# A change to a kernel

A Trainium2 kernel in raw Bass for eight cores. Each change is traced through the code before it is run; then its result is given, and at the end why.

## The inputs

From the reference program:

~~~python
D_MODEL = 1024
BATCH = 4
SEQ = 4096
DEPTH = 1
N_META = 16
CONV_WIDTH = D_MODEL
CONV_KERNEL = 31
POOL_WIDTH = D_MODEL
POOL_WINDOWS = (2, 4, 8, 16)
N_POOL_GROUPS = len(POOL_WINDOWS)
POOL_GROUP_DIM = POOL_WIDTH // N_POOL_GROUPS
N_BRANCHES = 2
D_FF = int(math.ceil(8 * D_MODEL / 3 / 256) * 256)
D_IN = 2 * CONV_WIDTH + POOL_WIDTH + N_BRANCHES * D_MODEL
RMS_EPS = 1e-6
LN_EPS = 1e-5
kernel_name = "hybrid_conv_pool_gated_encoder_block"
def setup_inputs(seed: int = 0) -> dict:
    key = jax.random.key(seed)
    ks = jax.random.split(key, 24)
    f32 = jnp.float32
    L, D = DEPTH, D_MODEL
    def nrm(k, shape, fan_in):
        return jax.random.normal(k, shape, f32) * (fan_in ** -0.5)
    def gain(k, shape):
        return 1.0 + 0.05 * jax.random.normal(k, shape, f32)
    return {
        "x": jax.random.normal(ks[0], (BATCH, SEQ, D), f32),
        "meta_tokens": jax.random.normal(ks[1], (N_META, D), f32),
        "g_mix": gain(ks[2], (L, D)),
        "w_in": nrm(ks[3], (L, D, D_IN), D),
        "b_gate": 0.02 * jax.random.normal(ks[4], (L, N_BRANCHES * D), f32),
        "w_dw": nrm(ks[5], (L, CONV_KERNEL, CONV_WIDTH), CONV_KERNEL),
        "b_dw": 0.02 * jax.random.normal(ks[6], (L, CONV_WIDTH), f32),
        "ln_g": gain(ks[7], (L, CONV_WIDTH)),
        "ln_b": 0.02 * jax.random.normal(ks[8], (L, CONV_WIDTH), f32),
        "w_conv_out": nrm(ks[9], (L, CONV_WIDTH, D), CONV_WIDTH),
        "w_pool": nrm(ks[10], (L, N_POOL_GROUPS, POOL_GROUP_DIM, POOL_GROUP_DIM), POOL_GROUP_DIM),
        "pool_scale": gain(ks[11], (L, POOL_WIDTH)),
        "w_pool_out": nrm(ks[12], (L, POOL_WIDTH, D), POOL_WIDTH),
        "w_o": nrm(ks[13], (L, D, D), D),
        "g_ffn": gain(ks[14], (L, D)),
        "w_ffn_gate": nrm(ks[15], (L, D, D_FF), D),
        "w_ffn_up": nrm(ks[16], (L, D, D_FF), D),
        "w_ffn_down": nrm(ks[17], (L, D_FF, D), D_FF),
        "g_final": gain(ks[18], (D,)),
    }
~~~

## The kernel

This version passes the check below. Parts that the changes do not touch are left out, as marked.

~~~python
import numpy as np
import ml_dtypes
import concourse.bass as bass
import concourse.mybir as mybir
from concourse.bass_utils import run_bass_kernel_spmd
F32 = mybir.dt.float32
BF16 = mybir.dt.bfloat16
ALU = mybir.AluOpType
AF = mybir.ActivationFunctionType
D = 1024
KC = 8
SEQ = 4096
BATCH = 4
NMETA = 16
DFF = 2816
NFC = DFF // 128
NCORES = 8
TOK = 2048
TT = 1024
NT = TOK // TT
NB = 2
HALO = 16
HALF = (TOK + 2 * HALO) // 2
HW = 528
XROWS = TOK + 2 * HALO
WINS = (2, 4, 8, 16)
RMS_EPS = 1e-6
LN_EPS = 1e-5
RING = 16
UNIT = 1024
REPN = 7 * HW + 524
ROWT = 104
NROW = XROWS // ROWT
BLK = 416
NBLK = XROWS // BLK
PC_BGA, PC_BGB, PC_LNG, PC_LNB, PC_PSC, PC_BDW, PC_EPS = 0, 8, 16, 32, 48, 56, 72
PC_COLS = 73
P1_STEPS = """
v3 v3 p6 v3 x2 v3 x2 v3 x2 k0
v4 x2 v4 x2 v4 p7 v4 x2 k1
v4 x2 v5 x2 v5 x2 v5 x2 p4 k2
v5 x2 v5 x2 v6 x4 p5 k3
v6 x2 v6 x2 v6 x2 v6 x2 k4
v7 v7 p2 x1 v7 x2 k5
v7 x2 v7 x1 k6
p3 x3 c7 x3 S1 e7 p0/ T p0/ S2 x2 S3 x2 n0 n1 p1 n2 n3 x4 M n4 n5 n6 n7
""".split()
NSG = 4
PE_VT = (6, 7)
def schedule():
    st = [("gain",), ("chain", 0, 0), ("chain", 0, 1), ("prod", 0, 0)]
    def row(n):
        if n + 2 < NROW:
            st.append(("chain", 0, n + 2))
        st.append(("ut", 0, n))
        if n + 1 < NROW:
            st.append(("prod", 0, n + 1))
    for n in range(4):
        row(n)
    for b in range(NBLK):
        for c, more in ((0, (4,)), (1, (5,)), (2, (6, 7))):
            st.append(("vg", 0, c, b))
            for d in more:
                if 4 * b + d < NROW:
                    row(4 * b + d)
    st += [("vgdone", 0, c) for c in range(3)] + [("upark", 0)]
    blocks, due = {}, []
    def pools(c, k):
        for _ in range(k):
            b = blocks[c] = blocks.get(c, -1) + 1
            st.append(("pool", 0, c, b))
        if b == NBLK - 1:
            due.extend(("pass", 0, c, half, j) for half in range(2) for j in range(c // 2 + 2))
    for s in P1_STEPS:
        k = int(s[1:2] or 0) if s not in ("T", "M") else 0
        if s[0] == "v":
            b = blocks[s] = blocks.get(s, -1) + 1
            st.append(("vg", 0, k, b))
            if b == NBLK - 1:
                st.append(("vgdone", 0, k))
        elif s[0] == "p":
            pools(k, NBLK if len(s) == 2 else 2 if k not in blocks else 3)
        elif s[0] == "x":
            st.extend(due[:k])
            del due[:k]
        elif s[0] == "k":
            st += [("conv", 0, k, 0), ("conv", 0, k, 1)]
        elif s == "M":
            st += [("merge", 0, g) for g in range(4)]
        else:
            st += [{"c": ("conv", 0, k, 0), "e": ("conv", 0, k, 1), "S": ("S%d" % k, 0), "T": ("stats", 0), "n": ("norm", 0, k)}[s[0]]]
    assert not due
    st.append(("S1", 1))
    pairs = [(c, b) for c in range(KC) for b in range(NB)]
    for i in range(NT):
        st += [("gates", i) + p for p in pairs[:NSG]]
        if i == 0:
            st += [("stats", 1), ("S2", 1), ("S3", 1), ("aload", 0, 0), ("aload", 0, 1), ("spark", 1)]
        st += [("po", i) + p for p in pairs[:2]]
        for n, p in enumerate(pairs):
            st.append(("co", i) + p)
            if n + NSG < 16:
                st.append(("gates", i) + pairs[n + NSG])
            if n + 2 < 16:
                st.append(("po", i) + pairs[n + 2])
            if n == 9:
                st += [("xres", i, t) for t in range(3)]
        for s in range(8):
            st.append(("wo", i, s))
            if s:
                st.append(("vchain", i, s - 1))
            if s:
                st.append(("vprod", i, s - 1))
        st += [("vchain", i, 7), ("wodone", i), ("ffn", i, 0, 0), ("ffn", i, 1, 0), ("vt", i, 6), ("vprod", i, 7), ("vt", i, 7),
               ("ffn", i, 0, 1), ("ffn", i, 1, 1)]
        nxt = i + 1 < NT
        if nxt:
            st += [("uload", i + 1), ("sload", 1), ("dload", 1, 0), ("dload", 1, 1)]
        for f in range(2, NFC):
            st += [("ffn", i, f, 0), ("ffn", i, f, 1)]
            if nxt and f % 2 == 1 and f < 19:
                c = (f - 3) // 2
                st.append(("norm", 1, c))
                if c + 2 < KC:
                    st.append(("dload", 1, c + 2))
# ... lines 126 to 130 left out
STEPS = schedule()
def units_of(st):
    k, a = st[0], st[1:]
    if k == "vg":
        return [f"gate{a[1]}", f"val{a[1]}"]
    if k == "co":
        return [f"co{a[1]}"]
    if k == "wo":
        return [f"wo{c}" for c in range(KC)]
    if k == "ffn":
        return [f"fg{a[1]}", f"fu{a[1]}"]
    if k == "down":
        return [f"fd{a[1]}_{t}" for t in range(NFC // 2)]
    names = {"pool": ("pool",), "conv": ("cw",), "gates": ("gA", "gB"), "merge": ("pw", "qw")}.get(k, ())
    return [f"{n}{a[1]}" for n in names]
# ... lines 146 to 172 left out
GROUPS = [g for st in STEPS for g in groups_of(st)]
G = {key: n for n, (key, _) in enumerate(GROUPS)}
ORD = {}
for _key, _stream in GROUPS:
    ORD[_key] = 1 + sum(s == _stream for _, s in GROUPS[:G[_key]])
SEQ_U = []
FREE = {}
# ... lines 180 to 186 left out
TAKE = {k: li for li, k in enumerate(SEQ_U)}
UNITS = list(dict.fromkeys(n for _, n in SEQ_U))
NU = len(UNITS)
SLOW = {(i, f"fd0_{t}"): (NFC // 2) * i + t + 1 for i in range(NT) for t in range(NFC // 2)}
LAST_USE = {}
for _n, _st in enumerate(STEPS):
    for _u in units_of(_st):
        LAST_USE[_st[1], _u] = _n
NORMS = []
SQUARES = []
# ... lines 197 to 208 left out
NI = {k: n for n, k in enumerate(NORMS)}
SI = {k: n for n, k in enumerate(SQUARES)}
VROWS = [k for k in NORMS if k[0] == "v"]
UB = {k: n % 3 for n, k in enumerate(VROWS)}
BY_PE = {k for k in VROWS if k[2] in PE_VT}
TR = {k: 16 * sum(x not in BY_PE and UB[x] == UB[k] for x in VROWS[:n + 1]) for n, k in enumerate(VROWS)}
VG = [st[1:] for st in STEPS if st[0] == "vg"]
POOLS = list(dict.fromkeys(st[2] for st in STEPS if st[0] == "pool"))
PO_N = {c: n for n, c in enumerate(POOLS)}
PASSES = {c: 2 * sum(x // 2 + 1 for x in POOLS[:n]) for n, c in enumerate(POOLS)}
AT = (0, 1, 2, 0, 1, 0, 1, 0)
AT_N = [sum(AT[x] == AT[c] for x in range(c + 1)) for c in range(KC)]
CV = [st[2:] for st in STEPS if st[0] == "conv"]
SUMS = [cv for cv in CV if cv[0]]
XUSES = (3, 3, 2)
def sg_before(a):
    n = VG.index(a)
    return max(0, n - 1)
def build_nc():
    nc = bass.Bass("TRN2", target_bir_lowering=False)
    xe = nc.dram_tensor("xe", [XROWS, D], F32, kind="ExternalInput")
    wst = nc.dram_tensor("wst", [NU, 128, UNIT], F32, kind="ExternalInput")
    wpt_d = nc.dram_tensor("wpt", [128, 4 * 512], F32, kind="ExternalInput")
    pc_d = nc.dram_tensor("pc", [128, PC_COLS], F32, kind="ExternalInput")
    gb_d = nc.dram_tensor("gb", [128, 3 * D], F32, kind="ExternalInput")
    id_d = nc.dram_tensor("ident", [128, 128], BF16, kind="ExternalInput")
    sel_d = nc.dram_tensor("sel", [128, 128], F32, kind="ExternalInput")
    ic_d = nc.dram_tensor("invc", [128, 32], F32, kind="ExternalInput")
    a_d = nc.dram_tensor("a_scr", [NT * KC, 2, 128, HW], BF16, kind="Internal")
    u_d = nc.dram_tensor("u_scr", [128, KC, NB, 512], BF16, kind="Internal")
    m_d = nc.dram_tensor("m_scr", [KC, 128, NB * 512], BF16, kind="Internal")
    n_d = nc.dram_tensor("n_scr", [NT * KC, 128, 1024], BF16, kind="Internal")
    c_d = nc.dram_tensor("c_scr", [KC, 128, 1024], F32, kind="Internal")
    s_d = nc.dram_tensor("s_scr", [2, 128, 512], F32, kind="Internal")
    gm_d = nc.dram_tensor("gm", [1, D], F32, kind="ExternalInput")
    out_d = nc.dram_tensor("out", [TOK, D], F32, kind="ExternalOutput")
    base0 = (nc.sbuf_base + 63) // 64 * 64
    top = nc.sbuf_top
    def alloc_at(name, shape, dt, off):
        return nc.alloc_sbuf_tensor_at(name, list(shape), dt, offset=off)
    class Area:
        def __init__(self, start, end):
            self.cur = start
            self.end = end
        def get(self, name, shape, dt):
            size = int(np.prod(shape[1:])) * mybir.dt.size(dt)
            off = self.cur
            self.cur += (size + 63) // 64 * 64
            assert self.cur <= self.end, (name, self.cur, self.end)
            return alloc_at(name, shape, dt, off)
        def hole(self, size):
            off = self.cur
            self.cur += size
            assert self.cur <= self.end, (size, self.cur, self.end)
            return Area(off, off + size)
# ... lines 264 to 271 left out
    stats = fix.get("stats", [128, len(NORMS), 4], F32)
# ... lines 273 to 291 left out
    x0 = [alloc_at(f"x0_{s}", [128, D], F32, r_d.cur + 4 * D * s) for s in range(8)]
# ... lines 293 to 298 left out
    rep = [r_rep.get(f"rep{i}", [128, 8 * HW], BF16) for i in range(2)]
# ... lines 300 to 320 left out
    sq = r_s.get("sq", [128, 2, 512], F32)
# ... lines 322 to 324 left out
    mean = r_n.get("mean", [128, 512], F32)
    rstd = r_n.get("rstd", [128, 512], F32)
# ... lines 327 to 334 left out
    psum = [nc.alloc_psum_tensor(f"ps{i}", [128, 512], F32) for i in range(8)]
    def bank(key):
        return psum[G[key] % 8]
    def sem(name):
        return nc.alloc_semaphore(name)
    s_mm, s_dt = sem("s_mm"), sem("s_dt")
    s_ev = {name: sem("s_" + name) for name in dict.fromkeys(x for _, x in GROUPS)}
    s_sq, s_me, s_rs, s_nrm = sem("s_sq"), sem("s_me"), sem("s_rs"), sem("s_nrm")
    s_cq, s_acc, s_sum = sem("s_cq"), sem("s_acc"), sem("s_sum")
    s_pass, s_edge, s_m2T, s_mB = (sem("s_" + x) for x in ("pass", "edge", "m2T", "mB"))
    s_const, s_wps = sem("s_const"), sem("s_wps")
    s_mean, s_root, s_rstd, s_sub, s_mul, s_swish = (sem("s_" + x) for x in ("mean", "root", "rstd", "sub", "mul", "swish"))
    s_mg = sem("s_mg")
    d_sp, d_sl = sem("d_sp"), sem("d_sl")
    d_cp = [sem(f"d_cp{i}") for i in range(2)]
    d_cl = [sem(f"d_cl{i}") for i in range(2)]
    d_gm = sem("d_gm")
# ... lines 352 to 356 left out
    d_x0 = [sem(f"d_x0{i}") for i in range(8)]
    d_out = [sem(f"d_out{i}") for i in range(8)]
    d_as = [[sem(f"d_as{i}{b}") for b in range(3)] for i in range(NT)]
    d_rep = [sem(f"d_rep{i}") for i in range(2)]
    d_n = [[sem(f"d_n{i}{c}") for c in range(KC)] for i in range(NT)]
    d_act = [sem(f"d_act{o}") for o in range(2)]
    d_up, d_ub, d_m2 = sem("d_up"), sem("d_ub"), sem("d_m2")
    d_mp = [sem(f"d_mp{i}") for i in range(2)]
    d_tr = [sem(f"d_tr{i}") for i in range(3)]
    def wt(i, name):
        return ring[TAKE[i, name] % RING]
    def pcc(col, c):
        return pc[:, col + c:col + c + 1]
    def conv_out(c, hf):
        return dB[c % 2] if hf else d_sb[:, c, :, :]
    def ln_in(i, c):
        return (lb[c % 2][:], lbh[c % 2][:]) if i else (d_sb[:, c, :, :], ash[:, c, :, :])
    def added(c, hf):
        return 2 * (SUMS.index((c, hf)) + 1)
    def stat(key):
        n = NI[key]
        return [stats[:, n, k:k + 1] for k in range(4)]
    def norm_rows(key):
        return ROWT if key[0] == "u" else 128
    def tensor_program(e):
        def begin(key):
            g = G[key]
            if g >= 8:
                before, stream = GROUPS[g - 8]
                e.wait_ge(s_ev[stream], ORD[before])
            return psum[g % 8]
        def have(i, name):
            li = TAKE[i, name]
            e.wait_ge(d_w[li % RING], 16 * (li // RING + 1))
            return ring[li % RING]
        def mm8(out, w, rhs_of):
            for k in range(KC):
                m = e.matmul(out, lhsT=w[:, k * 128:(k + 1) * 128], rhs=rhs_of(k), start=(k == 0), stop=(k == KC - 1))
            return m
        u2 = uT[:].rearrange("p k a m -> p k (a m)")
        for st in STEPS:
# ... lines 398 to 410 left out
            elif kind == "vg":
                c, b = st[2], st[3]
                e.wait_ge(s_ev["ut"], 4 * b + 4)
                for name in ("gate", "val"):
                    w = have(i, f"{name}{c}")
                    o = begin((name,) + st[1:])
                    mm8(o[:, 0:BLK], w, lambda k: u2[:, k, b * BLK:(b + 1) * BLK]).then_inc(s_mm, 1)
            elif kind == "gain":
                e.wait_ge(s_const, 2)
                e.wait_ge(d_gm, 16)
                for h in range(2):
# ... lines 422 to 425 left out
                w = have(i, f"pool{c}")
                o = begin(st)
                mm8(o[:, 0:BLK], w, lambda k: u2[:, k, b * BLK:(b + 1) * BLK]).then_inc(s_mm, 1)
            elif kind == "conv":
                c, n = st[2], st[3]
                w = have(i, f"cw{c}")
                e.wait_ge(d_rep[n], 32 * (c + 1))
                for r in range(2):
                    o = begin(("conv", i, c, n, r))
                    for q in range(4):
                        for j in range(4):
                            g = 4 * r + j
                            m = e.matmul(o[32 * j:32 * j + 32, :], lhsT=w[:, (4 * g + q) * 32:(4 * g + q) * 32 + 32],
# ... lines 439 to 509 left out
            elif kind == "down":
                h, q = st[2], st[3]
                if h == 0:
                    e.wait_ge(s_ev["fT"], ORD["fu", i, NFC - 1, q])
                tiles = range(4 * q, 4 * q + 4)
                def part(s, o, t):
                    w = have(i, f"fd{h}_{t}") if q == 0 and s == 0 else wt(i, f"fd{h}_{t}")
                    for j in range(2):
                        m = e.matmul(o[:], lhsT=fT[:, 2 * t + j, s * 128:(s + 1) * 128], rhs=w[:, j * 512:(j + 1) * 512],
                                     start=(t == 0 and j == 0), stop=(t == NFC // 2 - 1 and j == 1))
                    return m
# ... lines 521 to 535 left out
    def scalar_program(e):
        def square(key, src, n, acc, scratch):
            if SI[key] > 0:
                e.wait_ge(s_sq, SI[key])
            e.activation(out=scratch, in_=src, func=AF.Square, scale=1.0 / 32.0, accum_out=acc[0:n, :]).then_inc(s_sq, 1)
        for st in STEPS:
            kind, i = st[0], st[1] if len(st) > 1 else 0
            if kind == "gain":
                for h in range(2):
                    e.wait_ge(s_mm, G["gain", h] + 1)
                    e.activation(out=gb[:, 0, h * 512:(h + 1) * 512], in_=bank(("gain", h))[:], func=AF.Copy).then_inc(s_ev["gain"], 1)
            elif kind == "chain":
                idx = st[2]
                e.wait_ge(d_x0[idx % 8], 16 * (idx // 8 + 1))
                square(("u", i, idx), x0[idx % 8][0:ROWT, :], ROWT, stat(("u", i, idx))[0], sqj0[0:ROWT, :])
            elif kind == "upark":
                e.wait_ge(d_wpt, 16)
                e.wait_ge(d_pc, 16)
                for g in range(4):
                    for ee in range(2):
                        x = e.activation(out=wps[:, g, ee * 256:ee * 256 + 256], in_=wpt[:, g, ee * 256:ee * 256 + 256],
                                         func=AF.Copy, scale=pcc(PC_PSC, 2 * g + ee))
                    x.then_inc(s_wps, 1)
                e.activation(out=hbg[:], in_=pc[:, PC_BGA:PC_BGA + 16], func=AF.Copy, scale=0.5).then_inc(s_wps, 1)
            elif kind == "vchain":
                s = st[2]
                e.wait_ge(s_ev["wo"], ORD["wo", i, s, 1])
                square(("v", i, s), h1[s][:], 128, stat(("v", i, s))[0], sqj[:])
            elif kind in ("ut", "vt"):
# ... lines 565 to 568 left out
                src3 = bank(st).bitcast(BF16)[:].rearrange("p (k c) -> p k c", k=KC)[:, :, 0:n]
                e.activation(out=dst[:, :, c0:c0 + n], in_=src3, func=AF.Copy).then_inc(s_ev[kind], 1)
            elif kind == "vg":
                key = ("gate",) + st[1:]
# ... lines 573 to 575 left out
                e.activation(out=sg[VG.index(st[1:]) % 2][:], in_=bank(key)[:, 0:BLK], func=AF.Tanh,
                             scale=0.5).then_inc(s_ev["sg"], 1)
            elif kind == "pool":
                c, b = st[2], st[3]
# ... lines 580 to 583 left out
                e.wait_ge(s_mm, G[st] + 1)
                e.activation(out=p2[:, b * BLK:(b + 1) * BLK], in_=bank(st)[:, 0:BLK], func=AF.Copy).then_inc(s_ev["psb"], 1)
            elif kind == "conv":
                c, hf = st[2], st[3]
# ... lines 588 to 593 left out
                for r in range(2):
                    key = ("conv", i, c, hf, r)
                    e.wait_ge(s_mm, G[key] + 1)
                    e.activation(out=conv_out(c, hf)[:, r, :], in_=bank(key)[:], func=AF.Identity, bias=pcc(PC_BDW, 2 * c + r),
                                 scale=0.5).then_inc(s_ev["dv"], 1)
                if c == 0:
                    dst = acc_qB if hf else acc_q
# ... lines 601 to 604 left out
                e.wait_ge(s_ev["dv"], ORD["conv", i, c, hf, 1])
                e.activation(out=dst[:], in_=conv_out(c, hf)[:] if hf else conv_out(c, hf), func=AF.Square).then_inc(s_cq, 1)
            elif kind == "merge":
                g = st[2]
                for k2 in range(2):
                    for h in range(2):
                        key = ("merge", i, g, k2, h)
                        e.wait_ge(s_mm, G[key] + 1)
                        e.activation(out=wm[:, 2 * g + k2, h * 512:(h + 1) * 512], in_=bank(key)[:],
                                     func=AF.Copy).then_inc(s_ev["wm"], 1)
            elif kind == "stats":
                key = ("st", i, 0)
                e.wait_ge(s_acc, added(KC - 1, i))
                if i:
                    e.wait_ge(s_mul, KC)
                e.wait_ge(s_mm, G[key] + 1)
                e.activation(out=mean[:], in_=bank(key)[:], func=AF.Copy, scale=1.0 / D).then_inc(s_mean, 1)
                e.activation(out=rstd[:], in_=bank(key)[:], func=AF.Square, scale=1.0 / D).then_inc(s_ev["msq"], 1)
            elif kind == "S2":
                e.wait_ge(s_ev["var"], i + 1)
                e.activation(out=rstd[:], in_=rstd[:], func=AF.Sqrt, bias=pcc(PC_EPS, 0), scale=1.0).then_inc(s_root, 1)
            elif kind == "norm":
                c = st[2]
                e.wait_ge(s_mul, KC * i + c + 1)
                src, dst = ln_in(i, c)
                for r in range(2):
                    e.activation(out=dst[:, r, 0:512], in_=src[:, r, :], func=AF.Silu, bias=pcc(PC_LNB, 2 * c + r),
                                 scale=pcc(PC_LNG, 2 * c + r)).then_inc(s_swish, 1)
            elif kind == "gates":
                c, b = st[2], st[3]
                n = 2 * c + b
                if n == 0:
                    e.wait_ge(s_wps, 5)
                    if i == 0:
                        e.wait_ge(s_ev["aT"], len(VG))
                        for half in range(2):
                            for k in range(2):
                                e.wait_ge(d_as[half][k], 16 * AT.count(k))
                        for k in range(2):
                            e.wait_ge(d_mp[k], 64)
                    else:
                        e.wait_ge(s_ev["fT"], ORD["fu", i - 1, NFC - 1, 1])
                if n >= NSG:
                    e.wait_ge(s_mg, 16 * i + n - NSG + 1)
                for ab in range(2):
                    key = ("g",) + st[1:] + (ab,)
                    e.wait_ge(s_mm, G[key] + 1)
                    e.activation(out=(sgA, sgB)[ab][n % NSG][:], in_=bank(key)[:], func=AF.Tanh,
                                 bias=hbg[:, 8 * ab + c:8 * ab + c + 1], scale=0.5).then_inc(s_ev["gt"], 1)
            elif kind == "ffn":
                key = ("fg",) + st[1:]
# ... lines 656 to 658 left out
                e.wait_ge(s_mm, G[key] + 1)
                e.activation(out=sgf[(n - 1) % 3][:], in_=bank(key)[:], func=AF.Silu).then_inc(s_ev["sgf"], 1)
            elif kind == "down":
                h, q = st[2], st[3]
# ... lines 663 to 665 left out
    def vector_program(e):
        def mean_eps(key):
            n = norm_rows(key)
            ms, rs, me, _ = stat(key)
            e.wait_ge(s_sq, SI[key] + 1)
            e.tensor_scalar(out=me[0:n, :], in0=ms[0:n, :], scalar1=RMS_EPS, scalar2=None, op0=ALU.add).then_inc(s_me, 1)
        def product(key, src, dst, n, g_ap):
            rs = stat(key)[1]
            e.wait_ge(s_rs, NI[key] + 1)
            return e.scalar_tensor_tensor(out=dst, in0=src, scalar=rs[0:n, :], in1=g_ap, op0=ALU.mult, op1=ALU.mult)
        for st in STEPS:
# ... lines 677 to 679 left out
            elif kind == "prod":
                idx = st[2]
                if idx == 0:
                    e.wait_ge(s_ev["gain"], 2)
                e.wait_ge(d_x0[idx % 8], 16 * (idx // 8 + 1))
                if idx >= 4:
                    e.wait_ge(s_mm, G["ut", 0, idx - 4] + 1)
                product(("u", i, idx), x0[idx % 8][0:ROWT, :], ub0[idx % 4][0:ROWT, :], ROWT, gb[0:ROWT, 0, :]).then_inc(s_nrm, 1)
            elif kind == "vchain":
                mean_eps(("v", i, st[2]))
# ... lines 690 to 725 left out
            elif kind == "pass":
# ... lines 727 to 755 left out
                else:
# ... lines 757 to 762 left out
                    if n >= 2:
                        e.wait_ge(d_mp[n % 2], 16 * (n // 2))
                    e.scalar_tensor_tensor(out=mb[n % 2][:], in0=sums, scalar=1.0 / w, in1=psb[:, :, 520:1032],
                                           op0=ALU.mult, op1=ALU.subtract).then_inc(s_edge, 1)
# ... lines 767 to 774 left out
                e.wait_ge(s_acc, added(KC - 1, i))
                for acc in (acc_sB, acc_qB) if i else (acc_s, acc_q):
                    e.tensor_tensor(out=acc[:, 0, :], in0=acc[:, 0, :], in1=acc[:, 1, :], op=ALU.add).then_inc(s_sum, 1)
            elif kind == "S2":
                e.wait_ge(s_ev["msq"], i + 1)
                e.wait_ge(s_mm, G["st", i, 1] + 1)
                e.scalar_tensor_tensor(out=rstd[:], in0=bank(("st", i, 1))[:], scalar=1.0 / D, in1=rstd[:],
                                       op0=ALU.mult, op1=ALU.subtract).then_inc(s_ev["var"], 1)
            elif kind == "S3":
                e.wait_ge(s_root, i + 1)
                e.reciprocal(out=rstd[:], in_=rstd[:]).then_inc(s_rstd, 1)
            elif kind == "norm":
                c = st[2]
                n = KC * i + c + 1
                mn, rs = (meanB, rstdB) if i else (mean, rstd)
                if i:
                    if c == 0:
                        e.wait_ge(d_sl, 32)
                    e.wait_ge(d_cl[c % 2], 16 * (c // 2 + 1))
                elif c == 0:
                    e.wait_ge(s_mean, 1)
                    e.wait_ge(s_rstd, 1)
                    e.wait_ge(s_cq, CV.index((KC - 1, 0)) + 1)
                t = ln_in(i, c)[0]
                e.tensor_tensor(out=t, in0=t, in1=mn[:].unsqueeze(1).to_broadcast([128, 2, 512]), op=ALU.subtract).then_inc(s_sub, 1)
                e.wait_ge(s_sub, n)
                e.tensor_tensor(out=t, in0=t, in1=rs[:].unsqueeze(1).to_broadcast([128, 2, 512]), op=ALU.mult).then_inc(s_mul, 1)
            elif kind == "po":
                n = 2 * st[2] + st[3]
                t = sgB[n % NSG][:]
                e.wait_ge(s_ev["gt"], ORD[("g",) + st[1:] + (1,)])
                e.wait_ge(s_mm, G[st] + 1)
                e.scalar_tensor_tensor(out=t, in0=t, scalar=1.0, in1=bank(st)[:], op0=ALU.add, op1=ALU.mult).then_inc(s_ev["po"], 1)
            elif kind == "co":
                c, b = st[2], st[3]
# ... lines 810 to 813 left out
                e.scalar_tensor_tensor(out=ta, in0=ta, scalar=1.0, in1=bank(st)[:], op0=ALU.add,
                                       op1=ALU.mult).then_inc(s_ev["co"], 1)
                e.wait_ge(s_ev["po"], ORD[("po",) + st[1:]])
                e.wait_ge(s_ev["co"], ORD[st])
                e.tensor_tensor(out=mT[i][:, c, b * 512:(b + 1) * 512], in0=ta, in1=tb, op=ALU.add).then_inc(s_mg, 1)
# ... lines 819 to 829 left out
                    e.wait_ge(s_mm, G[key] + 1)
                    e.scalar_tensor_tensor(out=h1[s][:, hs], in0=bank(key)[:], scalar=0.5, in1=xt[i][s % 3][:, hs],
                                           op0=ALU.mult, op1=ALU.add).then_inc(s_ev["wo"], 1)
            elif kind == "ffn":
                f, b = st[2], st[3]
                key = ("fu",) + st[1:]
                e.wait_ge(s_ev["sgf"], ORD[("fg",) + st[1:]])
                e.wait_ge(s_mm, G[key] + 1)
                e.tensor_tensor(out=fT[:, f, b * 512:(b + 1) * 512], in0=bank(key)[:], in1=sgf[(ORD[key] - 1) % 3][:],
                                op=ALU.mult).then_inc(s_ev["fT"], 1)
            elif kind == "down":
                h, q = st[2], st[3]
                tiles = range(4 * q, 4 * q + 4)
                def add(s):
                    ho = h1[s][:, h * 512:(h + 1) * 512]
                    key = ("down", i, h, s)
                    if h == 0:
                        e.wait_ge(s_sq, SI["v", i, s] + 1)
                        e.wait_ge(s_nrm, NI["v", i, s] + 1)
                    e.wait_ge(s_mm, G[key] + 1)
                    e.tensor_tensor(out=ho, in0=bank(key)[:], in1=ho, op=ALU.add).then_inc(s_ev["dn"], 1)
                def both(s):
                    ms, _, me, mt = stat(("f", i, s))
                    e.wait_ge(s_sq, SI["f", i, s, 1] + 1)
                    e.scalar_tensor_tensor(out=me, in0=ms, scalar=RMS_EPS, in1=mt, op0=ALU.add, op1=ALU.add).then_inc(s_me, 1)
                def last(s):
                    if i == 0 and s == 0:
                        e.wait_ge(d_gb[2], 16)
                    for p in range(2):
                        ho = h1[s][:, p * 512:(p + 1) * 512]
                        x = product(("f", i, s), ho, ho, 128, gb[:, 0, p * 512:(p + 1) * 512])
                        x.then_inc(s_nrm if p else s_fp, 1)
# ... lines 862 to 876 left out
    def gpsimd_program(e):
        todo = [0]
        def weights(k):
            for li in range(todo[0], min(todo[0] + k, len(SEQ_U))):
                if li >= RING:
                    before = SEQ_U[li - RING]
                    if before in SLOW and not before[1].endswith(f"_{NFC // 2 - 1}"):
                        e.wait_ge(s_dt, SLOW[before] - before[0])
                    else:
                        e.wait_ge(s_mm, FREE[before])
                e.dma_start(out=ring[li % RING][:], in_=wst.ap()[UNITS.index(SEQ_U[li][1])]).then_inc(d_w[li % RING], 16)
            todo[0] = min(todo[0] + k, len(SEQ_U))
        def power(key):
            n = norm_rows(key)
            _, rs, me, _ = stat(key)
            e.wait_ge(s_me, NI[key] + 1)
            e.tensor_tensor(out=rs[0:n, :], in0=me[0:n, :], in1=nhalf[0:n, 0:1], op=ALU.pow).then_inc(s_rs, 1)
        e.memset(ones[:], 1.0).then_inc(s_const, 1)
        e.memset(nhalf[:], -0.5).then_inc(s_const, 1)
        weights(2)
        e.wait_ge(s_const, 2)
        for n, st in enumerate(STEPS):
            kind, i = st[0], st[1] if len(st) > 1 else 0
            if kind == "chain":
                power(("u", i, st[2]))
                if st[2] in (0, 2, 6, 9, 12, 15, 18):
                    weights(2)
            elif kind == "vchain":
                power(("v", i, st[2]))
            elif kind == "down" and st[2] == 1:
                for s in range(4 * st[3], 4 * st[3] + 4):
                    power(("f", i, s))
            weights(sum(LAST_USE[st[1], u] == n for u in units_of(st)))
    def sync_program(e):
        def x_load(idx):
            if idx >= 8:
                e.wait_ge(s_nrm, NI["u", 0, idx - 8] + 1)
            if idx >= 4:
                e.wait_ge(d_x0[(idx - 4) % 8], 16 * ((idx - 4) // 8 + 1))
            r = ROWT * idx
            src = bass.AP(xe, (r // HALF + 2 * (r % HALF)) * D, [[2 * D, ROWT], [1, D]])
            e.dma_start(out=x0[idx % 8][0:ROWT, :], in_=src).then_inc(d_x0[idx % 8], 16)
        def res_load(i, s):
            if s >= 3:
                e.wait_ge(s_ev["wo"], ORD["wo", i, s - 3, 1])
            elif i:
                e.wait_ge(s_mm, G["down", i - 1, 1, 7] + 1)
            else:
                e.wait_ge(s_ev["var"], NT)
            r0 = i * TT + HALO + s // 4 + 256 * (s % 4)
            e.dma_start(out=xt[i][s % 3][:], in_=bass.AP(xe, r0 * D, [[2 * D, 128], [1, D]])).then_inc(d_xt[s % 3], 16)
        def store_a(c):
            e.wait_ge(s_ev["aT"], max(ORD["val", 0, c, b] for b in range(NBLK)))
            for half in range(2):
                e.dma_start(out=a_d.ap()[KC * half + c].rearrange("a p m -> p a m"),
                            in_=aT[AT[c]][:, :, 512 * half:512 * half + HW]).then_inc(d_as[half][AT[c]], 16)
        def load_rep(c, hf):
            if c:
                e.wait_ge(s_mm, G["conv", 0, c - 1, hf, 1] + 1)
            e.wait_ge(d_as[hf][AT[c]], 16 * AT_N[c])
            for a in range(2):
                src = bass.AP(a_d, ((KC * hf + c) * 2 + a) * 128 * HW + 1 - a, [[8 * HW, 16], [1, 4], [1, REPN]])
                e.dma_start(out=rep[hf][64 * a:64 * a + 64, 0:REPN], in_=src).then_inc(d_rep[hf], 16)
        e.dma_start(out=grow[:], in_=gm_d.ap()).then_inc(d_gm, 16)
        x_load(0)
        e.dma_start(out=ident[:], in_=id_d.ap()).then_inc(d_id, 16)
        for idx in range(1, NROW):
            x_load(idx)
        e.dma_start(out=pc[:], in_=pc_d.ap()).then_inc(d_pc, 16)
        e.dma_start(out=wpt[:], in_=wpt_d.ap().rearrange("p (g c) -> p g c", g=4)).then_inc(d_wpt, 16)
        e.dma_start(out=sel[:], in_=sel_d.ap()).then_inc(d_sel, 16)
        e.dma_start(out=invc[:], in_=ic_d.ap().rearrange("p (g o c) -> p g o c", g=4, o=2)).then_inc(d_ic, 16)
        for st in STEPS:
            kind, i = st[0], st[1] if len(st) > 1 else 0
# ... lines 951 to 955 left out
            elif kind == "upark":
                e.wait_ge(s_ev["ut"], NROW)
                e.dma_start(out=u_d.ap(), in_=uT[:, :, :, 520:1032]).then_inc(d_up, 16)
            elif kind == "conv":
                c, hf = st[2], st[3]
                if c + 1 < KC:
                    load_rep(c + 1, hf)
                if hf:
                    e.wait_ge(s_ev["dv"], ORD["conv", i, c, hf, 1])
                    e.dma_start(out=c_d.ap()[c].rearrange("p (r m) -> p r m", r=2), in_=dB[c % 2][:]).then_inc(d_cp[c % 2], 16)
            elif kind == "pass" and st[3] == 1 and st[4] == st[2] // 2 + 1:
                n = PO_N[st[2]]
                e.wait_ge(s_mB, n + 1)
                e.dma_start(out=m_d.ap()[st[2]], in_=mb[n % 2][:].rearrange("p o m -> p (o m)")).then_inc(d_mp[n % 2], 16)
            elif kind == "norm":
                c = st[2]
                e.wait_ge(s_swish, 2 * (KC * i + c + 1))
                e.dma_start(out=n_d.ap()[KC * i + c].rearrange("p (r m) -> p r m", r=2),
                            in_=ln_in(i, c)[1][:, :, 0:512]).then_inc(d_n[i][c], 16)
            elif kind == "spark":
                e.wait_ge(s_mean, 2)
                e.dma_start(out=s_d.ap()[0], in_=mean[:]).then_inc(d_sp, 16)
                e.wait_ge(s_rstd, 2)
                e.dma_start(out=s_d.ap()[1], in_=rstd[:]).then_inc(d_sp, 16)
                for k in (1, 2):
                    e.dma_start(out=gb[:, k % 2, :], in_=gb_d.ap()[:, k * D:(k + 1) * D]).then_inc(d_gb[k], 16)
            elif kind == "sload":
                e.wait_ge(s_ev["wo"], ORD["wo", 0, 7, 1])
                e.wait_ge(d_sp, 32)
                e.dma_start(out=meanB[:], in_=s_d.ap()[0]).then_inc(d_sl, 16)
                e.dma_start(out=rstdB[:], in_=s_d.ap()[1]).then_inc(d_sl, 16)
            elif kind == "dload":
                c = st[2]
                if c >= 2:
                    e.wait_ge(d_n[1][c - 2], 16)
                else:
                    e.wait_ge(d_cp[c], 64)
                e.dma_start(out=lb[c % 2][:], in_=c_d.ap()[c].rearrange("p (r m) -> p r m", r=2)).then_inc(d_cl[c % 2], 16)
            elif kind == "aload":
                o = st[2]
# ... lines 996 to 1001 left out
                for c in range(KC):
                    e.wait_ge(d_n[i][c], 16)
                    src = bass.AP(n_d, (KC * i + c) * 131072 + 16384 * o, [[512, 32], [32768, 4], [1, 512]])
                    e.dma_start(out=actT[i][:, c, o, :], in_=src).then_inc(d_act[o], 16)
            elif kind == "uload":
                e.wait_ge(s_mm, G["wo", i - 1, 7, 1] + 1)
                e.wait_ge(d_up, 16)
                e.dma_start(out=uB[:], in_=u_d.ap()).then_inc(d_ub, 16)
            elif kind == "mload":
                e.wait_ge(s_mm, G["fu", i - 1, NFC - 1, 1] + 1)
                for k in range(2):
                    e.wait_ge(d_mp[k], 64)
                e.dma_start(out=m2T[:].rearrange("p c o m -> p c (o m)"), in_=m_d.ap().rearrange("c p n -> p c n")).then_inc(d_m2, 16)
            elif kind == "xres":
                res_load(i, st[2])
# ... lines 1017 to 1030 left out
        for s in range(8):
            e.wait_ge(d_out[s], 32 * NT)
    with nc.Block() as block:
        block.tensor(tensor_program)
# ... lines 1035 to 1039 left out
def _weight_units(inputs):
    f32 = np.float32
    def sl(w, c0):
        return np.asarray(w, f32)[0][:, c0:c0 + 128].reshape(KC, 128, 128).transpose(1, 0, 2).reshape(128, UNIT)
# ... lines 1044 to 1046 left out
    wst = np.zeros((NU, 128, UNIT), f32)
    for n, name in enumerate(UNITS):
        key = name.rstrip("0123456789")
# ... lines 1050 to 1054 left out
        idx = int(name[len(key):])
        if key in ("pw", "qw"):
# ... lines 1057 to 1060 left out
        elif key == "cw":
# ... lines 1062 to 1066 left out
                    for q in range(4):
                        for o in range(2):
                            k = 2 * (4 * q + sh) + (2 - a) - o - 1
                            if 0 <= k < 31:
                                for g in range(8):
                                    m[a, ch, sh, g, q, o, ch] = taps[k, :, g]
            wst[n] = m.reshape(128, UNIT)
        else:
            w, c0 = where[key]
            wst[n] = sl(inputs[w], c0 + 128 * idx)
    return wst
def _host_inputs(inputs):
    f32 = np.float32
    x = np.asarray(inputs["x"], f32)
    meta = np.asarray(inputs["meta_tokens"], f32)
    def fm(v):
        return np.ascontiguousarray(np.asarray(v, f32).reshape(KC, 128).T)
# ... lines 1084 to 1100 left out
    T = SEQ + NMETA
    shared = {"wst": _weight_units(inputs), "gm": np.ascontiguousarray(gb[0:1, 0:D]), "pc": pc, "gb": gb, "ident": ident, "sel": sel.reshape(128, 128),
              "wpt": np.ascontiguousarray(wpt)}
    maps = []
    for core in range(NCORES):
        b, half = core // 2, core % 2
        xe = np.zeros((XROWS, D), f32)
# ... lines 1108 to 1125 left out
_NC_CACHE = {}
def kernel(**inputs):
    maps = _host_inputs(inputs)
    if "nc" not in _NC_CACHE:
        _NC_CACHE["nc"] = build_nc()
    nc = _NC_CACHE["nc"]
    res = run_bass_kernel_spmd(nc, maps, core_ids=list(range(NCORES)))
    out = np.empty((BATCH, SEQ, D), np.float32)
    for core in range(NCORES):
        b, half = core // 2, core % 2
        out[b, half * TOK:(half + 1) * TOK] = res.results[core]["out"]
    return out
~~~

## The check

Each version is built for the chip and then run in the instruction-level simulator with its race detector on. The run must end, and the outputs must be finite and agree with the reference within bounds. A version can fail by a data race, a semaphore race, a deadlock, NaN or inf, wrong values, a read of memory that it has not written, or a refusal by the build. The simulator fills memory that was never written with NaN and refuses most reads of bytes that still belong to an earlier tile. The race detector takes semaphore waits and drains, with what follows from them, as order. Queue order serves between TensorE's matmuls and transposes, except in the row-tile case below; on another engine it does not order a compute instruction's write after an earlier compute instruction's read, whatever the distance. It also counts as data races, when nothing orders them, two engines on one PSUM bank and 32-partition quadrant, reads included; two matmuls from different row tiles of one tiling mode into one bank and quadrant; and two Pool instructions in which different Q7 cores both read or both write the same 16 partitions, the cores being counted from each operand's start partition. A wait on an engine's compute instruction covers its earlier compute instructions. Most reads of SBUF or PSUM bytes last written under another tensor's name are refused, padding included.

## Change 1, to the kernel above

~~~diff
--- before.py
+++ after.py
@@ -36,34 +36,38 @@
 PC_BGA, PC_BGB, PC_LNG, PC_LNB, PC_PSC, PC_BDW, PC_EPS = 0, 8, 16, 32, 48, 56, 72
 PC_COLS = 73
 P1_STEPS = """
-v3 v3 p6 v3 x2 v3 x2 v3 x2 k0
-v4 x2 v4 x2 v4 p7 v4 x2 k1
-v4 x2 v5 x2 v5 x2 v5 x2 p4 k2
-v5 x2 v5 x2 v6 x4 p5 k3
-v6 x2 v6 x2 v6 x2 v6 x2 k4
-v7 v7 p2 x1 v7 x2 k5
-v7 x2 v7 x1 k6
-p3 x3 c7 x3 S1 e7 p0/ T p0/ S2 x2 S3 x2 n0 n1 p1 n2 n3 x4 M n4 n5 n6 n7
+v3 v3 y p6 v3 x2 v3 x2 v3 x2 k0
+v4 x2 v4 x2 y v4 p7 v4 x2 k1
+v4 x2 v5 x2 y v5 x2 v5 x2 p4 k2
+v5 x2 v5 x2 y v6 x4 p5 k3
+v6 x2 v6 x2 y v6 x2 v6 x2 k4
+v7 v7 p2 x1 y v7 x2 k5
+v7 x2 y v7 x1 k6
+p3 y x3 c7 S1 x3 e7 p0/ T p0/ Z1 S2 S3 Z Z2 n0 n1 M n2 n3 x4 g0 g1 g2 n4 n5 p1 n6 n7 Z3 x4
 """.split()
 NSG = 4
 PE_VT = (6, 7)
 def schedule():
-    st = [("gain",), ("chain", 0, 0), ("chain", 0, 1), ("prod", 0, 0)]
+    st = [("gain",), ("chain", 0, 0), ("chain", 0, 1), ("chain", 0, 2), ("prod", 0, 0), ("prod", 0, 1)]
     def row(n):
+        if n + 3 < NROW:
+            st.append(("chain", 0, n + 3))
+        st.append(("ut", 0, n))
         if n + 2 < NROW:
-            st.append(("chain", 0, n + 2))
-        st.append(("ut", 0, n))
-        if n + 1 < NROW:
-            st.append(("prod", 0, n + 1))
+            st.append(("prod", 0, n + 2))
     for n in range(4):
         row(n)
     for b in range(NBLK):
-        for c, more in ((0, (4,)), (1, (5,)), (2, (6, 7))):
+        for c, more in ((0, (4, 5)), (1, (6, 7)), (2, ())):
             st.append(("vg", 0, c, b))
+            if b == NBLK - 1:
+                st.append(("vgdone", 0, c))
             for d in more:
                 if 4 * b + d < NROW:
                     row(4 * b + d)
-    st += [("vgdone", 0, c) for c in range(3)] + [("upark", 0)]
+    st.append(("maps", 0))
+    pairs = [(c, b) for c in range(KC) for b in range(NB)]
+    copies = [(c, hf) for c in range(KC) for hf in range(2)]
     blocks, due = {}, []
     def pools(c, k):
         for _ in range(k):
@@ -72,7 +76,7 @@
         if b == NBLK - 1:
             due.extend(("pass", 0, c, half, j) for half in range(2) for j in range(c // 2 + 2))
     for s in P1_STEPS:
-        k = int(s[1:2] or 0) if s not in ("T", "M") else 0
+        k = int(s[1:2] or 0)
         if s[0] == "v":
             b = blocks[s] = blocks.get(s, -1) + 1
             st.append(("vg", 0, k, b))
@@ -83,26 +87,29 @@
         elif s[0] == "x":
             st.extend(due[:k])
             del due[:k]
+        elif s == "y":
+            st += [("copy", 0) + copies.pop(0) for _ in range(2)]
+        elif s[0] == "Z":
+            st.append((f"S{k}" if k else "stats", 1))
+        elif s[0] == "g":
+            st.append(("gates", 0) + pairs[k])
         elif s[0] == "k":
             st += [("conv", 0, k, 0), ("conv", 0, k, 1)]
         elif s == "M":
             st += [("merge", 0, g) for g in range(4)]
         else:
             st += [{"c": ("conv", 0, k, 0), "e": ("conv", 0, k, 1), "S": ("S%d" % k, 0), "T": ("stats", 0), "n": ("norm", 0, k)}[s[0]]]
-    assert not due
-    st.append(("S1", 1))
-    pairs = [(c, b) for c in range(KC) for b in range(NB)]
+    assert not due and not copies
     for i in range(NT):
-        st += [("gates", i) + p for p in pairs[:NSG]]
+        st += [("gates", i) + p for p in pairs[(0 if i else 3):NSG]]
         if i == 0:
-            st += [("stats", 1), ("S2", 1), ("S3", 1), ("aload", 0, 0), ("aload", 0, 1), ("spark", 1)]
-        st += [("po", i) + p for p in pairs[:2]]
+            st += [("aload", 0, 0), ("aload", 0, 1), ("spark", 1), ("upark", 0)]
+        st += [("po", i) + p for p in pairs[:NSG]]
         for n, p in enumerate(pairs):
             st.append(("co", i) + p)
             if n + NSG < 16:
                 st.append(("gates", i) + pairs[n + NSG])
-            if n + 2 < 16:
-                st.append(("po", i) + pairs[n + 2])
+                st.append(("po", i) + pairs[n + NSG])
             if n == 9:
                 st += [("xres", i, t) for t in range(3)]
         for s in range(8):
@@ -111,12 +118,12 @@
                 st.append(("vchain", i, s - 1))
             if s:
                 st.append(("vprod", i, s - 1))
-        st += [("vchain", i, 7), ("wodone", i), ("ffn", i, 0, 0), ("ffn", i, 1, 0), ("vt", i, 6), ("vprod", i, 7), ("vt", i, 7),
-               ("ffn", i, 0, 1), ("ffn", i, 1, 1)]
+        st += [("vchain", i, 7), ("vprod", i, 7), ("wodone", i), ("ffn", i, 0, 0), ("vt", i, 6), ("ffn", i, 1, 0), ("vt", i, 7),
+               ("ffn", i, 2, 0), ("ffn", i, 0, 1), ("ffn", i, 1, 1), ("ffn", i, 2, 1)]
         nxt = i + 1 < NT
         if nxt:
             st += [("uload", i + 1), ("sload", 1), ("dload", 1, 0), ("dload", 1, 1)]
-        for f in range(2, NFC):
+        for f in range(3, NFC):
             st += [("ffn", i, f, 0), ("ffn", i, f, 1)]
             if nxt and f % 2 == 1 and f < 19:
                 c = (f - 3) // 2
@@ -342,6 +349,7 @@
     s_sq, s_me, s_rs, s_nrm = sem("s_sq"), sem("s_me"), sem("s_rs"), sem("s_nrm")
     s_cq, s_acc, s_sum = sem("s_cq"), sem("s_acc"), sem("s_sum")
     s_pass, s_edge, s_m2T, s_mB = (sem("s_" + x) for x in ("pass", "edge", "m2T", "mB"))
+    s_cpy = sem("s_cpy")
     s_const, s_wps = sem("s_const"), sem("s_wps")
     s_mean, s_root, s_rstd, s_sub, s_mul, s_swish = (sem("s_" + x) for x in ("mean", "root", "rstd", "sub", "mul", "swish"))
     s_mg = sem("s_mg")
@@ -429,7 +437,7 @@
             elif kind == "conv":
                 c, n = st[2], st[3]
                 w = have(i, f"cw{c}")
-                e.wait_ge(d_rep[n], 32 * (c + 1))
+                e.wait_ge(s_cpy, CV.index((c, n)) + 1)
                 for r in range(2):
                     o = begin(("conv", i, c, n, r))
                     for q in range(4):
@@ -548,7 +556,7 @@
                 idx = st[2]
                 e.wait_ge(d_x0[idx % 8], 16 * (idx // 8 + 1))
                 square(("u", i, idx), x0[idx % 8][0:ROWT, :], ROWT, stat(("u", i, idx))[0], sqj0[0:ROWT, :])
-            elif kind == "upark":
+            elif kind == "maps":
                 e.wait_ge(d_wpt, 16)
                 e.wait_ge(d_pc, 16)
                 for g in range(4):
@@ -615,14 +623,14 @@
             elif kind == "stats":
                 key = ("st", i, 0)
                 e.wait_ge(s_acc, added(KC - 1, i))
-                if i:
-                    e.wait_ge(s_mul, KC)
                 e.wait_ge(s_mm, G[key] + 1)
-                e.activation(out=mean[:], in_=bank(key)[:], func=AF.Copy, scale=1.0 / D).then_inc(s_mean, 1)
-                e.activation(out=rstd[:], in_=bank(key)[:], func=AF.Square, scale=1.0 / D).then_inc(s_ev["msq"], 1)
+                mn, rs = (sq[:, 0, :], sq[:, 1, :]) if i else (mean[:], rstd[:])
+                e.activation(out=mn, in_=bank(key)[:], func=AF.Copy, scale=1.0 / D).then_inc(s_mean, 1)
+                e.activation(out=rs, in_=bank(key)[:], func=AF.Square, scale=1.0 / D).then_inc(s_ev["msq"], 1)
             elif kind == "S2":
                 e.wait_ge(s_ev["var"], i + 1)
-                e.activation(out=rstd[:], in_=rstd[:], func=AF.Sqrt, bias=pcc(PC_EPS, 0), scale=1.0).then_inc(s_root, 1)
+                rs = sq[:, 1, :] if i else rstd[:]
+                e.activation(out=rs, in_=rs, func=AF.Sqrt, bias=pcc(PC_EPS, 0), scale=1.0).then_inc(s_root, 1)
             elif kind == "norm":
                 c = st[2]
                 e.wait_ge(s_mul, KC * i + c + 1)
@@ -778,11 +786,13 @@
             elif kind == "S2":
                 e.wait_ge(s_ev["msq"], i + 1)
                 e.wait_ge(s_mm, G["st", i, 1] + 1)
-                e.scalar_tensor_tensor(out=rstd[:], in0=bank(("st", i, 1))[:], scalar=1.0 / D, in1=rstd[:],
+                rs = sq[:, 1, :] if i else rstd[:]
+                e.scalar_tensor_tensor(out=rs, in0=bank(("st", i, 1))[:], scalar=1.0 / D, in1=rs,
                                        op0=ALU.mult, op1=ALU.subtract).then_inc(s_ev["var"], 1)
             elif kind == "S3":
                 e.wait_ge(s_root, i + 1)
-                e.reciprocal(out=rstd[:], in_=rstd[:]).then_inc(s_rstd, 1)
+                rs = sq[:, 1, :] if i else rstd[:]
+                e.reciprocal(out=rs, in_=rs).then_inc(s_rstd, 1)
             elif kind == "norm":
                 c = st[2]
                 n = KC * i + c + 1
@@ -833,6 +843,8 @@
             elif kind == "ffn":
                 f, b = st[2], st[3]
                 key = ("fu",) + st[1:]
+                if i == 0 and f == 0 and b == 0:
+                    e.wait_ge(d_up, 16)
                 e.wait_ge(s_ev["sgf"], ORD[("fg",) + st[1:]])
                 e.wait_ge(s_mm, G[key] + 1)
                 e.tensor_tensor(out=fT[:, f, b * 512:(b + 1) * 512], in0=bank(key)[:], in1=sgf[(ORD[key] - 1) % 3][:],
@@ -893,14 +905,19 @@
             e.tensor_tensor(out=rs[0:n, :], in0=me[0:n, :], in1=nhalf[0:n, 0:1], op=ALU.pow).then_inc(s_rs, 1)
         e.memset(ones[:], 1.0).then_inc(s_const, 1)
         e.memset(nhalf[:], -0.5).then_inc(s_const, 1)
+        e.wait_ge(s_const, 2)
+        e.wait_ge(d_x0[1], 16)
         weights(2)
-        e.wait_ge(s_const, 2)
         for n, st in enumerate(STEPS):
             kind, i = st[0], st[1] if len(st) > 1 else 0
             if kind == "chain":
                 power(("u", i, st[2]))
-                if st[2] in (0, 2, 6, 9, 12, 15, 18):
+                if st[2] in (1, 3, 6, 8, 10, 12, 14):
                     weights(2)
+            elif kind == "copy":
+                c, hf = st[2], st[3]
+                e.wait_ge(d_rep[hf], 32 * (c + 1))
+                e.tensor_copy(out=rep[hf][64:128, 0:REPN], in_=rep[hf][0:64, 2:REPN + 2]).then_inc(s_cpy, 1)
             elif kind == "vchain":
                 power(("v", i, st[2]))
             elif kind == "down" and st[2] == 1:
@@ -914,15 +931,16 @@
             if idx >= 4:
                 e.wait_ge(d_x0[(idx - 4) % 8], 16 * ((idx - 4) // 8 + 1))
             r = ROWT * idx
-            src = bass.AP(xe, (r // HALF + 2 * (r % HALF)) * D, [[2 * D, ROWT], [1, D]])
-            e.dma_start(out=x0[idx % 8][0:ROWT, :], in_=src).then_inc(d_x0[idx % 8], 16)
+            src = bass.AP(xe, (r // HALF + 2 * (r % HALF)) * D, [[2 * D, ROWT], [512, 2], [1, 512]])
+            dst = x0[idx % 8][0:ROWT, :].rearrange("p (h n) -> p h n", h=2)
+            e.dma_start(out=dst, in_=src).then_inc(d_x0[idx % 8], 16)
         def res_load(i, s):
             if s >= 3:
                 e.wait_ge(s_ev["wo"], ORD["wo", i, s - 3, 1])
             elif i:
                 e.wait_ge(s_mm, G["down", i - 1, 1, 7] + 1)
             else:
-                e.wait_ge(s_ev["var"], NT)
+                e.wait_ge(d_sp, 32)
             r0 = i * TT + HALO + s // 4 + 256 * (s % 4)
             e.dma_start(out=xt[i][s % 3][:], in_=bass.AP(xe, r0 * D, [[2 * D, 128], [1, D]])).then_inc(d_xt[s % 3], 16)
         def store_a(c):
@@ -935,8 +953,8 @@
                 e.wait_ge(s_mm, G["conv", 0, c - 1, hf, 1] + 1)
             e.wait_ge(d_as[hf][AT[c]], 16 * AT_N[c])
             for a in range(2):
-                src = bass.AP(a_d, ((KC * hf + c) * 2 + a) * 128 * HW + 1 - a, [[8 * HW, 16], [1, 4], [1, REPN]])
-                e.dma_start(out=rep[hf][64 * a:64 * a + 64, 0:REPN], in_=src).then_inc(d_rep[hf], 16)
+                src = bass.AP(a_d, ((KC * hf + c) * 2 + a) * 128 * HW + 1 - a, [[1, 2], [8 * HW, 16], [1, REPN + 2]])
+                e.dma_start(out=rep[hf][32 * a:32 * a + 32, 0:REPN + 2], in_=src).then_inc(d_rep[hf], 16)
         e.dma_start(out=grow[:], in_=gm_d.ap()).then_inc(d_gm, 16)
         x_load(0)
         e.dma_start(out=ident[:], in_=id_d.ap()).then_inc(d_id, 16)
@@ -974,9 +992,9 @@
                             in_=ln_in(i, c)[1][:, :, 0:512]).then_inc(d_n[i][c], 16)
             elif kind == "spark":
                 e.wait_ge(s_mean, 2)
-                e.dma_start(out=s_d.ap()[0], in_=mean[:]).then_inc(d_sp, 16)
+                e.dma_start(out=s_d.ap()[0], in_=sq[:, 0, :]).then_inc(d_sp, 16)
                 e.wait_ge(s_rstd, 2)
-                e.dma_start(out=s_d.ap()[1], in_=rstd[:]).then_inc(d_sp, 16)
+                e.dma_start(out=s_d.ap()[1], in_=sq[:, 1, :]).then_inc(d_sp, 16)
                 for k in (1, 2):
                     e.dma_start(out=gb[:, k % 2, :], in_=gb_d.ap()[:, k * D:(k + 1) * D]).then_inc(d_gb[k], 16)
             elif kind == "sload":
@@ -1070,7 +1088,7 @@
                             if 0 <= k < 31:
                                 for g in range(8):
                                     m[a, ch, sh, g, q, o, ch] = taps[k, :, g]
-            wst[n] = m.reshape(128, UNIT)
+            wst[n] = m.reshape(2, 16, 2, 2, UNIT).transpose(2, 0, 3, 1, 4).reshape(128, UNIT)
         else:
             w, c0 = where[key]
             wst[n] = sl(inputs[w], c0 + 128 * idx)
~~~

### Trace

1. The hunks in diff order.
   - P1_STEPS gains `y`, `Z`, `Z1`–`Z3` and `g0 g1 g2`. `p1` moves behind `n5`.
   - `schedule()` runs the first chain and product steps one row further ahead, and emits `vgdone` inside the vg loop. `maps` replaces the early `upark`, and `copy`, stats-1 and gates steps become part of phase 1.
   - The gates, po, co, vprod and ffn orders change. `upark` now follows `spark`.
   - A new semaphore `s_cpy` appears. The conv matmul waits on it in place of `d_rep`.
   - The scalar kind `upark` becomes `maps`.
   - Stats, S2 and S3 of half 1 use `sq[:, 0, :]` and `sq[:, 1, :]`.
   - The first ffn product waits for `d_up`.
   - Pool waits `s_const` and `d_x0[1]` before its first weights, uses new chain indices, and runs `tensor_copy` on rep.
   - `x_load` is reshaped, `res_load` waits `d_sp`, `load_rep` fills 32 partitions per `a`, `spark` reads `sq`, and the host permutes the `cw` rows.

2. Rep geometry. REPN = 7·528 + 524 = 4220, so `REPN + 2` = 4222, which fits in 8·528 = 4224. The largest source offset inside one `a` plane (a = 0) is 1 + 1 + 15·4224 + 4221 = 67583, below 128·528 = 67584. The DMA writes partitions 0–63 as 32a + 16·lo + ch. The copy writes 64 + the same index, shifted by two columns. The old shift 0..3 is therefore 2·hi + lo. The host's `reshape(2, 16, 2, 2, UNIT).transpose(2, 0, 3, 1, 4)` gives the order hi, a, lo, ch, which agrees.

3. Does the copy race with other Pool work? Core 0 writes partitions 64–79 in the copy, while a 104-row `power` has core 4 there. The first copy waits `d_rep[0]` ≥ 32. That load follows `d_as`, the store waits for all five val blocks, and those need all 20 rows and hence every u-power. The v-powers come after wo, which follows the convs and so `s_cpy`. Order exists on both sides.

4. Copy numbering and liveness. `copies` pops (0,0), (0,1), (1,0) and so on, and CV has the same order, so `CV.index((c, n)) + 1` is right. There are eight `y`, which makes 16 copies, so the assert on `copies` holds. For c = 3 the `y` of line 4 follows k2, where sync issued `load_rep(3, ·)`. v3 ended on line 1. For c = 7, v7 has 3 + 2 blocks before k6, and the `y` stands after k6. The loads can therefore complete.

5. Initial weights: 2 + 7·2 = 16 units, the ring size, as before. Pool's `e.wait_ge(d_x0[1], 16)` precedes the next increment of that semaphore. Load 9 waits for `s_nrm` of row 1, which needs Pool's power(1), issued later than that wait. The semaphore is safe.

6. Half-1 statistics in `sq`. The vector reads and writes follow `msq`, `var` and `root` in turn, and spark waits `s_mean` 2 and `s_rstd` 2. What else shares the bytes of `sq` lies partly in omitted lines, so nothing is concluded about it.

7. Moved gates. The last P1 line ends `... S3 Z Z2 n0 n1 M n2 n3 x4 g0 g1 g2 n4 n5 p1 n6 n7 Z3 x4`. `g0` appends `("gates", 0, 0, 0)`, with n = 2·0 + 0 = 0. The diff leaves the scalar branch for gates unchanged, and among its opening waits it still has, for n == 0 and i == 0,
   `for k in range(2): e.wait_ge(d_mp[k], 64)`.
   Can both values be reached while ScalarE stands at g0? `d_mp` is incremented by sync: `e.dma_start(out=m_d.ap()[st[2]], ...).then_inc(d_mp[n % 2], 16)`, once per pool chunk, at the pass with half 1 and j = c//2 + 1.

8. Counting `d_mp`. POOLS in first-use order is 6, 7, 4, 5, 2, 3, 0, 1, so PO_N[0] = 6 and PO_N[1] = 7. Each parity has four chunks, and 64 needs all four. `d_mp[0]` receives 6, 4, 2, 0, and chunk 0's four passes are due after the second `p0/`. `d_mp[1]` receives 7, 5, 3, 1. Chunk 1's passes enter `due` only when block 4 of `p1` is appended, and they are emitted by the final `x4`. Before that, `d_mp[1]` can reach at most 3·16 = 48.

9. Could chunk 1's store happen while ScalarE waits? Two dependencies point back at ScalarE.
   - Sync follows STEPS in order. Before the pass of chunk 1 it meets `norm` c = 4, with `e.wait_ge(s_swish, 2 * (KC * i + c + 1))` = 10. `s_swish` is raised only by ScalarE's norm branch, twice per chunk, and n0–n3 give 8. n4 stands after g0 on ScalarE.
   - `p1` is evacuated by ScalarE's own pool branch, `e.activation(out=p2[:, b * BLK:(b + 1) * BLK], ...)`, also after g0 in its program.
   The first alone suffices. ScalarE waits for `d_mp[1]` ≥ 64, sync waits for `s_swish` ≥ 10, and ScalarE must raise that. The old order had every pass and norm before the first gates step, so the same wait was satisfiable.

10. Could an omitted line break the cycle? Lines 126–130 of `schedule` come after the phase-1 list and do not reorder it. The scalar gates branch, sync's norm branch and its pass branch are all printed. The Trainium skill's account of engines, each with its own in-order instruction stream joined only by semaphores, means ScalarE cannot step over its wait to reach n4.

11. Remaining places.
    - po runs four ahead. Gates n + 4 wait `s_mg` for n + 1, and both follow co n, so slots n % 4 of `sgA` and `sgB` are free again.
    - `upark` is issued late, but `fT`'s first write waits `d_up`, and `uload` waits it too.
    - `res_load` s = 0 waits `d_sp` 32, which follows the reads of `sq`.
    - `x_load` moves the same 1024 columns of each row.

12. Forecast. The cycle of steps 7–9 holds on every schedule: ScalarE at g0 waits for chunk 1's m store, sync stands at norm 4 waiting for ScalarE, and PE and VectorE run dry behind them. No race certain before that point was found, and the new operands look legal. The run is expected to stop in phase 1 with engines waiting on each other.

Verdict before the run: it deadlocks (chance of passing: 3 in 100).

### Result

The version deadlocked.

~~~text
DeadlockException: Deadlock detected!
simulate(): machine quiescent with 5 timeline(s) still parked — deadlock:
  Core 0: PE waits for PL, PL waits for PE.
  Core 0: PE is stuck at I-1764 (EventSemaphore, just before kernel.py:446): s_cpy (Sem130) is 10 and must be >= 11. PL I-9293 (TensorCopy, kernel.py:920) would add 1, but comes 3 instructions after I-9290, where PL is stuck; 5 more instructions would add to it.
  Core 0: PL is stuck at I-9290 (EventSemaphore, just before kernel.py:899): s_mm (Sem100) is 143 and must be >= 151. PE I-1781 (Matmult, kernel.py:446) would add 1, but comes 17 instructions after I-1764, where PE is stuck; 422 more instructions would add to it.
  Core 0: SP is stuck at I-9901 (EventSemaphore, just before kernel.py:957): s_mm (Sem100) is 143 and must be >= 145. PE I-1781 (Matmult, kernel.py:446) would add 1, but comes 17 instructions after I-1764, where PE is stuck; 422 more instructions would add to it.
  Core 0: ACT is stuck at I-6885 (EventSemaphore, just before kernel.py:605): s_mm (Sem100) is 143 and must be >= 144. PE I-1781 (Matmult, kernel.py:446) would add 1, but comes 17 instructions after I-1764, where PE is stuck; 422 more instructions would add to it.
  Core 0: DVE is stuck at I-8056 (EventSemaphore, just before kernel.py:730): s_dv (Sem107) is 20 and must be >= 22. ACT I-6886 (Activation, kernel.py:605) would add 1, but comes 1 instruction after I-6885, where ACT is stuck; 11 more instructions would add to it.
~~~

## Trying a fix

PE's `s_cpy` >= 11 belongs to conv (5,0). Its copy stands three Pool instructions past line 899, where a ring load waits for `s_mm` 151. PE has finished 2+20+76+25+20 = 143 groups; conv 5 adds four, the last two v7 blocks four more. In first-use order `gate7` and `val7` precede `pool2`, so the load that `p2` releases waits for v7's end, behind `k5`. The added `y` after `p2` puts copies (5,0) and (5,1) behind that load. They must precede `p2`; `load_rep(5, ...)` was issued at `k4`, so its data can arrive. Steps 7–9 found a second cycle, not yet reached: `g0` waits for `d_mp[1]` 64 before chunk 1's store. The gates must follow the last `x4`; dropping the wait could expose shared bytes.

~~~diff
--- before.py
+++ after.py
@@ -42,7 +42,7 @@
 v5 x2 v5 x2 y v6 x4 p5 k3
 v6 x2 v6 x2 y v6 x2 v6 x2 k4
-v7 v7 p2 x1 y v7 x2 k5
+v7 v7 y p2 x1 v7 x2 k5
 v7 x2 y v7 x1 k6
-p3 y x3 c7 S1 x3 e7 p0/ T p0/ Z1 S2 S3 Z Z2 n0 n1 M n2 n3 x4 g0 g1 g2 n4 n5 p1 n6 n7 Z3 x4
+p3 y x3 c7 S1 x3 e7 p0/ T p0/ Z1 S2 S3 Z Z2 n0 n1 M n2 n3 x4 n4 n5 p1 n6 n7 Z3 x4 g0 g1 g2
 """.split()
 NSG = 4
~~~

Copies (5,0) and (5,1) now need only earlier convs and stores. At the other `y` tokens, every pending ring load waits for matmuls that PE reaches before the conv needing the copy. With the gates last, all norms and chunk 1's store precede their wait, and ring order follows the new list. The pass count stays 56 and the copies 16. The remaining risk is a byte shared with `sq` or `wm`, or a wait in a left-out line. Chance of passing: 72 in 100.

The patched version passed the check.

The patched version passed, but was not run on a chip. No run tested either edit alone. Both cycles are gone; given up is the early start of `g0 g1 g2`. The `weights(sum(...))` line stays, so a later reorder can park Pool again. "The gates must follow the last `x4`" is too strong: in the printed code ScalarE's wait for `d_mp` need only come after ScalarE's own work that chunk 1's store needs, the `p1` copies and the norms up to `n7`. "All norms" is half 0's. Copies (5,0) and (5,1) also stand behind refills after v6 and `k4`. The lines that fill `SEQ_U` and `FREE` are left out, so first-use order is likely only; that Pool waited for 151 ahead of the copy stands in the message.

## Why change 1 failed

Refills are counted by retired units but take slots in `SEQ_U` order, so one may wait for a unit that retires later. Nothing PE needs first may stand behind it. Before the change conv waited on `d_rep` from sync, and half 0's passes and norms preceded the gates. A wait must not stand ahead of work of its own engine that its increment needs, directly or through another engine's queue. By the skill's hang page, an unsatisfiable set of semaphore waits hangs a kernel, so a chip would hang too.

The trace in hindsight. The forecast was right, but by a wrong cause: the run stopped at k5, long before g0. Step 12 is false in "ScalarE at g0 waits for chunk 1's m store", "sync stands at norm 4" and "PE and VectorE run dry": ACT and sync waited for `s_mm`, sync in `load_rep(6, 0)`, PE for `s_cpy`, and VectorE for `s_dv`. Step 4 closed the copies on the loads alone and never walked Pool's `weights`. Its "The loads can therefore complete" is false for this version: `load_rep(6, 0)` waited for conv 5, and the loads for c = 7 come later still. Step 9's "every pass and norm" is false: the `("norm", 1, c)` steps follow the first gates. Its cycle stands in the printed code, but was not run; the patched version lacks it, as its gates follow the final `x4`. Step 10 rested on left-out lines. The result settles none of step 6's doubt.

To carry over. When work that another engine waits for is added to a Pool program that also refills a weight ring, check at each refill before it that the slot's occupant has its last use ahead of that wait, as retirement order may differ from ring order. When a step is moved earlier, check that its waits need nothing, directly or through another engine's queue, that its own engine does only after them.
